# A change to a kernel

A Trainium2 kernel in raw Bass. Each change is traced through the code before it is run; then its result is given, and at the end why.

## The inputs

From the reference program:

~~~python
D_MODEL = 1024
BATCH = 1
SEQ = 1024
DEPTH = 1
DEC_BATCH = 8
DEC_SEQ = 4
PAST_LEN = 4096
PAGE_SIZE = 128
N_HEADS = 8
QK_NOPE = 64
QK_ROPE = 32
V_DIM = 64
Q_LORA = 384
KV_LORA = 256
CONV_DIM = 512
CONV_WIDTH = 31
D_FF = 2816
N_MEM = 256
MEM_HEADS = 4
MEM_HEAD_DIM = D_MODEL // MEM_HEADS
ROPE_BASE = 10000.0
EPS = 1e-6
QUERY_BLOCK = 128
NEG_INF = -1e30
ATTN_SCALE = (QK_NOPE + QK_ROPE) ** -0.5
MEM_SCALE = MEM_HEAD_DIM ** -0.5
D_IN = Q_LORA + KV_LORA + QK_ROPE + 2 * CONV_DIM
D_MIX = N_HEADS * V_DIM + CONV_DIM
kernel_name = 'hymba_mla_conformer_macaron_decoder_step'
~~~

The reference program's inputs, by name, type and shape:

~~~text
x_prompt: float32 [1, 1024, 1024]
x_sample: float32 [8, 4, 1024]
mem_prompt: float32 [1, 256, 1024]
cache_kv_latent: float32 [1, 320, 128, 256]
cache_k_rope: float32 [1, 320, 128, 32]
state_conv: float32 [1, 8, 30, 512]
cache_mem_k: float32 [1, 8, 256, 4, 256]
cache_mem_v: float32 [1, 8, 256, 4, 256]
page_table: int32 [8, 32]
ffn1_norm: float32 [1, 1024]
ffn1_w_gate: float32 [1, 1024, 2816]
ffn1_w_up: float32 [1, 1024, 2816]
ffn1_w_down: float32 [1, 2816, 1024]
mix_norm: float32 [1, 1024]
w_in: float32 [1, 1024, 1696]
q_norm: float32 [1, 384]
w_q_up: float32 [1, 384, 768]
kv_norm: float32 [1, 256]
w_k_up: float32 [1, 256, 8, 64]
w_v_up: float32 [1, 256, 8, 64]
conv_w: float32 [1, 31, 512]
conv_b: float32 [1, 512]
conv_ln_g: float32 [1, 512]
conv_ln_b: float32 [1, 512]
w_out: float32 [1, 1024, 1024]
cross_norm: float32 [1, 1024]
mem_norm: float32 [1, 1024]
w_cq: float32 [1, 1024, 1024]
w_mk: float32 [1, 1024, 1024]
w_mv: float32 [1, 1024, 1024]
w_co: float32 [1, 1024, 1024]
ffn2_norm: float32 [1, 1024]
ffn2_w_gate: float32 [1, 1024, 2816]
ffn2_w_up: float32 [1, 1024, 2816]
ffn2_w_down: float32 [1, 2816, 1024]
final_norm: float32 [1024]
~~~

## The kernel

This version passes the check below. Parts that the changes do not touch are left out, as marked.

~~~python
from contextlib import ExitStack
import numpy as np
import concourse.bass as bass
from concourse import mybir
F32 = mybir.dt.float32
F32R = mybir.dt.float32r
I32 = mybir.dt.int32
ALU = mybir.AluOpType
ACT = mybir.ActivationFunctionType
AX_X = mybir.AxisListType.X
P = 128
D_MODEL = 1024
SEQ = 1024
DEC_BATCH = 8
DEC_SEQ = 4
PAST_LEN = 4096
PAGE = 128
N_HEADS = 8
QK_NOPE = 64
QK_ROPE = 32
QK = QK_NOPE + QK_ROPE
V_DIM = 64
Q_LORA = 384
KV_LORA = 256
CONV_DIM = 512
CONV_WIDTH = 31
# ... lines 27 to 35 left out
NS = DEC_BATCH * DEC_SEQ
T = SEQ + NS
NTT = 3
TT = T // NTT
KC = D_MODEL // P
QT = SEQ // P
PAST = CONV_WIDTH - 1
# ... lines 43 to 52 left out
US = PAST + SEQ + DEC_BATCH * (PAST + DEC_SEQ)
U_S0 = PAST + SEQ
# ... lines 55 to 66 left out
G_LNG = 57
G_LNB = 61
N_G = 65
C_IDENT = 0
C_ONES = 128
C_CMASK = 256
C_ROT = 384
C_SEL = C_ROT + P
# ... lines 75 to 79 left out
C_SIN = C_COS + T
# ... lines 81 to 87 left out
    half = QK_ROPE // 2
# ... lines 89 to 108 left out
class Steps:
    def __init__(self, eng, sem):
        self.eng, self.sem, self.base, self.n, self.stack = eng, sem, 0, 0, []
    def mark(self, ins):
        ins.then_inc(self.sem, 1)
        self.n += 1
# ... lines 115 to 123 left out
def hybrid_layer(nc, a, o):
    ctx = ExitStack()
    with ctx:
        base0 = -(-nc.sbuf_base // 32) * 32
        limit = nc.sbuf_usable_end
        def at(name, shape, off, dt=F32):
            size = 4
            for s in shape[1:]:
                size *= s
            assert off + size <= limit, (name, off, size, limit)
            return nc.alloc_sbuf_tensor_at(name, shape, dt, offset=off)
        cur = [base0]
        def put(name, shape, dt=F32):
            off = cur[0]
# ... lines 138 to 142 left out
        x_off = cur[0]
# ... lines 144 to 152 left out
        gains = put("gains", [P, N_G])
        conv_w = put("conv_w", [P, 4, CONV_WIDTH])
        epsc = put("epsc", [P, 1])
# ... lines 156 to 159 left out
        c_s = put("c_s", [P, 2, NS])
        c_snat = put("c_snat", [P, KV_LORA])
        kr_s = put("kr_s", [P, NS])
        rest = cur[0]
        ident = const[:, C_IDENT:C_IDENT + P]
        ones = const[:, C_ONES:C_ONES + P]
        h_hi = at("h_hi", [P, KC, T], rest, F32R)
        h_lo = at("h_lo", [P, KC, T], rest + 4 * KC * T, F32R)
        h_end = rest + 8 * KC * T
        GMAX = max(FF_GROUPS)
        g_hi = at("g_hi", [P, GMAX, T], h_end, F32R)
        g_lo = at("g_lo", [P, GMAX, T], h_end + 4 * GMAX * T, F32R)
        tmp_ffn = h_end + 8 * GMAX * T
        x_in = at("x_in", [P, 2, D_MODEL], h_end)
# ... lines 174 to 183 stand in the diff
        nt_ffn = late_tiles("_ffn", tmp_ffn, tmp_ffn + 24 * TT, tmp_ffn + 36 * TT, tmp_ffn + 48 * TT)
        silu_t = at("silu_t", [P, NTT, TT], tmp_ffn)
        gated = at("gated", [P, NTT, TT], tmp_ffn + 12 * TT)
        z = at("z", [P, 6, T], h_end)
        z_end = h_end + 4 * 6 * T
        o_off = (limit - 4 * 9 * 512) // 32 * 32
# ... lines 190 to 202 stand in the diff
        st_in = at("st_in", [120, 2, CONV_DIM], x_off + 4 * 9 * (KV_LORA + QK_ROPE) + 4096)
# ... lines 204 to 220 stand in the diff
        SLOT = 4 * ROW_KEYS * KV_LORA
        kr_off = rest + SLOT
        c_off = [rest] + [kr_off + 8 * ROW_KEYS * QK_ROPE + n * SLOT for n in range(SLOTS - 1)]
        c_nat = [at("c_nat%d" % n, [P, ROW_KEYS, KV_LORA], off) for n, off in enumerate(c_off)]
        kr_nat = at("kr_nat", [P, 2, ROW_KEYS * QK_ROPE], kr_off)
# ... lines 226 to 274 left out
        ps = ctx.enter_context(nc.psum_tensor("ps", [P, 8, 512], F32))
# ... lines 276 to 284 left out
        x_landed = [sem("x_wq_and_ring0"), sem("x_wq_and_ring1")]
# ... lines 286 to 289 left out
        def product(pe, out, slot, c0, m, hi, lo, start, stop, first_of_unit=False):
# ... lines 291 to 295 left out
        gains_in_d, pages_in, aux_landed, rows_done = (
            sem(n) for n in ("gains_landed_and_ring", "pages_in_and_ring", "aux_landed", "rows_done"))
# ... lines 298 to 307 left out
            sem(n) for n in ("u_sig", "u_mul", "st_dve", "krot_mm_and_st_pe", "kr_done", "kvt_pe_krs_mm_and_cst_pe", "kvt_act",
                             "cst_act", "ns_done", "k_mm", "k_act", "v_mm", "v_dve"))
        st_pe, krs_mm, cs_mmx = (krot_mm, NTT), (kvt_pe, QT + 1), (kvt_pe, QT + 2)
# ... lines 311 to 313 left out
        x_moved, ropes_in, wq_split = sem("x_kept_and_back"), sem("ropes_in_and_ring"), sem("wq_split")
# ... lines 315 to 338 left out
        steps = Steps(nc.vector, chain)
# ... lines 340 to 362 left out
        sin = const[0:QK_ROPE, C_SIN:C_SIN + T]
        rot4 = const[:, C_ROT:C_ROT + P]
        rot = const[QK_NOPE:QK, C_ROT + QK_NOPE:C_ROT + QK]
        sel = const[QK_NOPE:QK, C_SEL:C_SEL + QK_ROPE]
        sel4 = const[QK_NOPE:QK, C_SEL:C_SEL + P]
        fold = const[:, C_FOLD:C_FOLD + P]
        ident_r = const[QK_NOPE:QK, C_IDENT + QK_NOPE:C_IDENT + QK]
        un_done = sem("un_done")
        uy_f = uy[:, :, :].rearrange("p a b -> p (a b)")
# ... lines 372 to 397 left out
        xo_hi, xo_lo = ([x[:, 0:4, SEQ:T].rearrange("p (h c) n -> p c h n", c=2) for x in pair]
                        for pair in ((h_hi, hx_hi), (h_lo, hx_lo)))
        norm_ends = [0, 0, 0]
# ... lines 401 to 491 stand in the diff
                                                         Norm.s_hi, Norm.s_lo)
            def __init__(self, g0, nt, hi, lo, early=True, split=True):
                self.g0, self.nt, self.rs, self.hi, self.lo, self.early = g0, nt, nt["rs"], hi, lo, early
                self.of, self.ot = norm_ends[:2]
                norm_ends[0] += KC * NTT
                norm_ends[1] += NTT
                if split:
                    self.splits_follow()
# ... lines 500 to 502 left out
            def split_done(self, tt, k=KC - 1):
                return self.s_lo, self.oh + (NTT * k + tt + 1 if self.early else KC * tt + k + 1)
# ... lines 505 to 545 left out
            def sum(self, pe, tt):
                pe.wait_ge(self.s_acc, self.of + NTT * (KC - 1) + tt + 1 if self.of else KC * (tt + 1))
                if tt >= 2:
                    pe.wait_ge(self.s_rt, self.ot + tt - 1)
                pe.matmul(ps[:, 6 + tt % 2, 0:TT], ones, self.nt["acc"][:, tt, :], start=True, stop=True).then_inc(self.s_ms, KC)
# ... lines 551 to 553 left out
            def root(self, act, tt):
                act.wait_ge(self.s_ms, self.of + KC * (tt + 1))
                if tt >= 2:
                    act.wait_ge(self.s_rs, self.ot + tt - 1)
                act.activation(self.nt["rt"][:, tt % 2, :], ps[:, 6 + tt % 2, 0:TT], ACT.Sqrt, bias=epsc[:, 0:1],
                               scale=1.0 / D_MODEL).then_inc(self.s_rt, 1)
# ... lines 560 to 565 left out
            def low(self, dve, tt, k):
                dve.wait_ge(self.s_hi, self.oh + (NTT * k + tt + 1 if self.early else KC * tt + k + 1))
                dve.scalar_tensor_tensor(
                    out=self.lo(k, tt * TT, TT), in0=x_res[:, k, tt * TT:(tt + 1) * TT],
                    scalar=gains[:, self.g0 + k:self.g0 + k + 1], in1=self.hi(k, tt * TT, TT).bitcast(F32),
                    op0=ALU.mult, op1=ALU.subtract).then_inc(self.s_lo, 1)
# ... lines 572 to 596 left out
            def __init__(self, nth, u0, norm, nxt, wg, wu, wd):
                self.u0, self.wg, self.wu, self.wd = u0, wg, wu, wd
                self.oc, self.od, self.nth = nth * self.CHUNKS, nth * self.DOWNS, nth
                self.norm, self.nxt = norm, nxt
# ... lines 601 to 667 left out
            def act(self, act):
                self.norm.roots(act)
                for r in range(FF_ROUNDS):
                    for gi, (c0, n) in enumerate(FF_SIZES):
                        with act.Fori(0, n) as c:
                            chunk = r * FF_SPAN + c0 + c
                            for tt in range(NTT):
                                act.wait_ge(self.gate_scaled, self.oc + NTT * chunk + tt + NTT + 1)
                                act.activation(silu_t[:, tt, :], silu_t[:, tt, :], ACT.Silu).then_inc(self.silu_done, 1)
                            for tt in range(NTT):
                                act.wait_ge(self.mul_done, self.oc + NTT * chunk + tt + NTT + 1)
                                act.activation(g_hi[:, bass.ds(c, 1), tt * TT:(tt + 1) * TT], gated[:, tt:tt + 1, :],
                                               ACT.Copy).then_inc(self.ghi_done, 1)
                for k in range(KC):
                    value = 2 * NTT + self.od + self.DOWNS - NTT * KC + NTT * k
                    if self.nth == 0:
                        self.nxt.taken_up(act, k, self.x_ready, value)
                        continue
                    for tt in range(NTT):
                        act.wait_ge(self.x_ready, value + tt + 1)
                        self.nxt.square(act, k, tt)
                    for tt in range(NTT):
                        x = x_res[:, k, tt * TT:(tt + 1) * TT]
                        act.wait_ge(self.nxt.s_sq, self.nxt.of + NTT * k + tt + 1)
                        act.activation(x, x, ACT.Copy, scale=gains[:, G_FINAL + k:G_FINAL + k + 1]).then_inc(y_gained[0], 1)
# ... lines 693 to 761 left out
        class OutProjection:
            mm_done, taken = sem("linear_mm"), sem("linear_taken")
            BLOCKS = 2 * KC
            def __init__(self, nth, name, u0, nxt, hi, lo):
                self.nxt, self.u0, self.o, self.hi, self.lo = nxt, u0, nth * NTT * self.BLOCKS, hi, lo
                self.w = a[name][0].rearrange("(k p) f -> p k f", p=P)
# ... lines 768 to 809 left out
            def act(self, act):
                for mb in range(KC):
                    self.nxt.taken_up(act, mb, self.taken, self.o + 2 * NTT + NTT * KC + NTT * mb)
# ... lines 813 to 822 left out
        ffn1_n = LateNorm(G_FFN1, nt_ffn, h_high, h_low, early=False)
        mix_n = LateNorm(G_MIX, nt_ffn, h_high, h_low)
# ... lines 825 to 835 stand in the diff
        fin_n = LateNorm(G_FINAL, nt_ffn, None, None, split=False)
        w_co = OutProjection(1, "w_co", U_CO, ffn2_n, hc_high, hc_low)
        ffn2 = FFN(1, U_FFN2, ffn2_n, fin_n, a["ffn2_w_gate"][0], a["ffn2_w_up"][0], a["ffn2_w_down"][0])
        TOK = [(t * P, P) for t in range(QT)] + [(SEQ, NS)]
# ... lines 840 to 842 left out
        def _(sp):
            sp.dma_start(const[:, :], a["const"]).then_inc(const_in, 16)
            for i, (c0, w) in enumerate(TOK):
                if i >= 2:
                    sp.wait_ge(xt_done, 2 * (i - 1))
                src = a["x_prompt"][0, c0:c0 + w, :] if i < QT else a["x_sample"].rearrange("b t d -> (b t) d")
# ... lines 849 to 866 left out
            for m, cols in enumerate([0, P, 2 * P, 3 * P, 4 * P, KR0]):
                sp.wait_ge(w_split, U_WIN + m - 1)
                sp.dma_start(dst[m % 2], wr[:, :, cols:cols + P]).then_inc(w_landed[m % 2], 16)
                if m == 1:
                    sp.wait_ge(*ffn1.done())
                    sp.dma_start(x_keep, x_res[:, :, :].rearrange("p k t -> p (k t)")).then_inc(x_moved, 16)
            with sp.Fori(0, 4) as j:
# ... lines 874 to 896 stand in the diff
            sp.wait_ge(cs_stored, 16 * CS_DMAS)
            sp.wait_ge(ropes_in, 16 * N_HEADS)
            for r in range(2):
                sp.wait_ge(rope_done, NTT * (r + 1))
                for n in range(4):
                    sp.dma_start(q_all[QK_NOPE:QK, 4 * r + n, :], qr_raw[n * QK_ROPE:(n + 1) * QK_ROPE, r, :]).then_inc(ropes_in, 16)
            sp.wait_ge(v_mm, QT)
            sp.dma_start(wk_raw, a["w_k_up"][0].rearrange("(k p) h d -> p k (h d)", p=P)).then_inc(aux_landed, 16)
            sp.wait_ge(ql_mm, 3)
            sp.dma_start(mem_in[:, :, :], a["mem_prompt"][0].rearrange("(t p) d -> p t d", p=P)).then_inc(aux_landed, 16)
# ... lines 907 to 937 left out
            def ring_load(g):
                b, c = g // 4, g % 4
                src = a["cache_mem_k" if c < 2 else "cache_mem_v"][0, b].rearrange("(t p) h d -> t p (h d)", p=P)[c % 2]
# ... lines 941 to 968 left out
        def _(pool):
# ... lines 970 to 977 left out
            def low_part(m, s, w=1024):
                pool.wait_ge(w_hi_done, 2 * m + s + 1)
                pool.tensor_tensor(w_lo[:, s, 0:w], w_raw[:, s, 0:w], w_hi[:, s, 0:w].bitcast(F32),
                                   ALU.subtract).then_inc(w_split, 1)
            pool.wait_ge(const_in, 16)
            split(0, 0, True)
            split(0, 1, True)
# ... lines 985 to 994 stand in the diff
                raw = raw.rearrange("p (h c) -> p h c", c=QK)
                parts = [(raw[:, :, c0:c1], *(x[:, k, N_HEADS * c0:N_HEADS * c1].rearrange("p (h c) -> p h c", h=N_HEADS)
                                             for x in (wq_hi, wq_lo))) for c0, c1 in ((0, QK_NOPE), (QK_NOPE, QK))]
                for src, hi, _ in parts:
                    pool.tensor_copy(hi, src).then_inc(wq_split, 1)
                for n, (src, hi, lo) in enumerate(parts):
                    pool.wait_ge(wq_split, 4 * k + n + 1)
                    pool.tensor_tensor(lo, src, hi.bitcast(F32), ALU.subtract).then_inc(wq_split, 1)
# ... lines 1003 to 1028 left out
        def _(pe):
# ... lines 1030 to 1048 left out
            def in_unit(m, s):
                pe.wait_ge(w_split, U_WIN + 2 * m + s + 1)
                for tt in range(NTT):
                    pe.wait_ge(z_dve, NTT * (2 * m + s) + tt + 1)
                    for k in range(KC):
                        mm = mix_n.product(pe, ps[:, NTT * s + tt, 0:TT], s, k, tt)
                    mm.then_inc(z_mm, 1)
            for s in range(2):
                in_unit(0, s)
                mix_n.sums_after(pe, s)
            with pe.Fori(1, 3) as m:
# ... lines 1060 to 1066 stand in the diff
                        if s == 0:
                            pe.wait_ge(z_dve, 8 * NTT - 4 + 4 * j + (1, 2, 4)[tt])
                        else:
                            pe.wait_ge(gate_rs, NTT * j + tt + 1)
                        for k in range(KC):
# ... lines 1072 to 1111 stand in the diff
                for k in range(2):
                    mm = product(pe, ps[:, i % 4, :], 0, k * 512 + (i // 2) * P, P,
# ... lines 1114 to 1121 stand in the diff
                for k in range(2):
                    hi, lo = (x[:, k, t * P:(t + 1) * P] for x in (ckv_hi, ckv_lo))
                    w = [x[:, 1, k * 512:(k + 1) * 512] for x in (w_hi, w_lo)]
                    mm = pe.matmul(ps[:, 4 + t % 2, :], hi, w[0], start=(k == 0), stop=False)
# ... lines 1126 to 1130 left out
            pe.wait_ge(*q_n.split_all())
            pe.wait_ge(k_act, 2 * N_HEADS)
            pe.wait_ge(v_dve, QT)
            pe.wait_ge(cs_act, 2)
            pe.wait_ge(wq_split, 12)
            def q_group(i):
                rope, n, tt = QG[i]
# ... lines 1138 to 1144 stand in the diff
                    pe.matmul(out, w[0], hi, start=(k == 0), stop=False)
                    pe.matmul(out, w[0], lo, start=False, stop=False)
                    mm = pe.matmul(out, w[1], hi, start=False, stop=(k == 2))
# ... lines 1148 to 1181 left out
            def values(i):
                t, hs = SETS[i]
                half, first, _ = half_of(i)
# ... lines 1185 to 1545 left out
        def _(act):
            for i, (c0, w) in enumerate(TOK):
                act.wait_ge(xt_done, 2 * i + 1)
                act.activation(x_res[:, 0:4, c0:c0 + w],
                               ps[:, 2 * (i % 2), :].rearrange("p (k n) -> p k n", k=4)[:, :, 0:w],
                               ACT.Copy).then_inc(xt_act, 1)
# ... lines 1552 to 1558 left out
                for k in range(KC):
                    ffn1_n.high(act, tt, k)
# ... lines 1561 to 1588 stand in the diff
                          a["state_conv"][0, :, DEC_SEQ:PAST, :].rearrange("b w c -> b (w c)")).then_inc(cs_stored, 16)
# ... lines 1590 to 1603 stand in the diff
                if rope:
                    act.activation(qr_raw[:, n, cols], ps[:, i % 6, 0:TT], ACT.Copy, scale=ATTN_SCALE).then_inc(q_ev, 1)
                    continue
                if n == 0 and tt == 0:
                    act.wait_ge(kv_stored, 16 * 4)
                    act.wait_ge(cs_stored, 16 * CS_DMAS)
                    act.wait_ge(st_dve, 8)
                    act.wait_ge(ropes_in, 16 * N_HEADS)
# ... lines 1612 to 1614 left out
            def exps(i):
# ... lines 1616 to 1619 left out
                for g in range(len(SETS[i][1])):
                    act.activation(p_t[:, i % 3, g * n:(g + 1) * n], set_scores(i)[:, g, :], ACT.Exp,
                                   bias=neg_max(i)[:, g:g + 1], scale=1.0).then_inc(exp_done, 1)
# ... lines 1623 to 1644 left out
            def d_exp(b, d):
# ... lines 1646 to 1649 left out
                if d < 2:
                    rows, out, src = P, p_soft[:, d * 512:(d + 1) * 512], ps[:, 4 + d, :]
                else:
                    rows, out, src = NS, p_soft[0:NS, 1024:1024 + NS], s_new[:, b, :]
# ... lines 1654 to 1820 left out
        def _(dve):
# ... lines 1822 to 1843 left out
            rs = mix_n.rs
            steps.mark(dve.memset(uy[:, 1:5, 0:PAST], 0.0))
            def z_scaled(m, s, tt):
                dve.wait_ge(z_mm, 2 * NTT * m + NTT * s + tt + 1)
                dve.tensor_tensor(z[:, bass.ds(2 * m + s, 1), tt * TT:(tt + 1) * TT], ps[:, NTT * s + tt:NTT * s + tt + 1, 0:TT],
                                  rs[:, tt:tt + 1, :], ALU.mult).then_inc(z_dve, 1)
# ... lines 1850 to 1854 left out
                    z_scaled(0, s, tt)
            with dve.Fori(1, 3) as m:
# ... lines 1857 to 1875 stand in the diff
                    dve.tensor_tensor(sig_t[:, tt, :], ps[:, NTT + tt, 0:TT], rs[:, tt, :], ALU.mult).then_inc(gate_rs, 1)
# ... lines 1877 to 1912 stand in the diff
            dve.tensor_scalar(rows[:, :], pages[:, :], float(ROWS), const[:, C_ROW:C_ROW + 1], ALU.mult,
                              ALU.add).then_inc(rows_done, 1)
# ... lines 1915 to 2226 left out
def kernel(**inputs):
# ... lines 2228 to 2236 left out
    a["const"] = nc.dram_tensor("in_const", (P, N_C), F32, kind="ExternalInput").ap()
# ... lines 2238 to 2241 left out
~~~

## The check

Each version is built for the chip and then run in the instruction-level simulator with its race detector on. The run must end, and the outputs must be finite and agree with the reference within bounds. A version can fail by a data race, a semaphore race, a deadlock, NaN or inf, wrong values, a read of memory that it has not written, or a refusal by the build. The simulator fills memory that was never written with NaN and refuses most reads of bytes that still belong to an earlier tile.

## Change 1, to the kernel above

~~~diff
--- before.py
+++ after.py
@@ -174,10 +174,6 @@
         vrows = at("vrows", [N_G, P], h_end + 8192)
         cwrows = at("cwrows", [CONV_WIDTH, CONV_DIM], h_end + 8192 + 512)
         y_out = at("y_out", [P, QT + 1, D_MODEL], rest)
-        def norm_tiles(tag, off):
-            sz = 4 * TT
-            return dict(sq=at("sq" + tag, [P, 4, TT], off), xn=at("xn" + tag, [P, 4, TT], off + 4 * sz),
-                        rt=at("rt" + tag, [P, 2, TT], off + 8 * sz), rs=at("rs" + tag, [P, 2, TT], off + 10 * sz))
         def late_tiles(tag, squares, factors, sums, roots):
             return dict(sq=at("sq" + tag, [P, NTT, TT], squares), rs=at("rs" + tag, [P, NTT, TT], factors),
                         acc=at("acc" + tag, [P, NTT, TT], sums), rt=at("rt" + tag, [P, 2, TT], roots))
@@ -190,13 +186,16 @@
         uy_off = o_off - 4 * 5 * US
         uy_off = uy_off // 32 * 32
         o_nat = at("o_nat", [P, QT + 1, N_HEADS * V_DIM], o_off)
-        nt_mix = norm_tiles("_mix", o_off)
+        nt_mix = dict(sq=at("sq_mix", [P, 3, TT], uy_off), rt=at("rt_mix", [P, 2, TT], o_off + 32 * TT), rs=at("rs_mix", [P, 2, TT], o_off + 40 * TT))
         uy = at("uy", [P, 5, US], uy_off)
         assert z_end <= uy_off, (z_end, uy_off)
+        XS = x_off + 4 * 9 * (KV_LORA + QK_ROPE) + 8704 + 4 * T
         cq_hi = at("cq_hi", [P, 3, T], rest, F32R)
-        cq_lo = at("cq_lo", [P, 3, T], rest + 12 * T, F32R)
-        ckv_hi = at("ckv_hi", [P, 2, T], rest + 24 * T, F32R)
-        ckv_lo = at("ckv_lo", [P, 2, T], rest + 32 * T, F32R)
+        cq_lo0 = at("cq_lo0", [P, T], rest + 12 * T, F32R)
+        cq_lo12 = at("cq_lo12", [P, 2, T], h_end + 4 * T, F32R)
+        ckv_hi = at("ckv_hi", [P, 2, T], XS, F32R)
+        ckv_lo = at("ckv_lo", [P, 2, T], h_end + 12 * T, F32R)
+        assert XS + 8 * T <= x_off + 4 * KC * T
         kv_stage = at("kv_stage", [P, QT + 1, KV_LORA], x_off)
         kr_stage = at("kr_stage", [P, QT + 1, QK_ROPE], x_off + 4 * 9 * KV_LORA)
         u_stage = at("u_stage", [NS, 2, CONV_DIM], x_off + 4 * 9 * (KV_LORA + QK_ROPE))
@@ -204,17 +203,19 @@
         u_new = at("u_new", [P, 4, NS], x_off + 4 * 9 * (KV_LORA + QK_ROPE) + 8192)
         kr_f = at("kr_f", [P, T], x_off + 4 * 9 * (KV_LORA + QK_ROPE) + 8704)
         q_all = at("q_all", [QK, N_HEADS, T], x_off)
-        v_all = at("v_all", [P, QT, N_HEADS, V_DIM + 1], rest + 40 * T)
-        v_end = rest + 40 * T + 4 * QT * N_HEADS * (V_DIM + 1)
+        v_all = at("v_all", [P, QT, N_HEADS, V_DIM + 1], rest + 20480)
+        v_end = rest + 20480 + 4 * QT * N_HEADS * (V_DIM + 1)
         k_all = at("k_all", [QK, N_HEADS, SEQ], v_end)
         assert v_end + 4 * N_HEADS * SEQ <= uy_off, (v_end, uy_off)
         wq_hi = at("wq_hi", [P, 3, N_HEADS * QK], o_off, F32R)
         wq_lo = at("wq_lo", [P, 3, N_HEADS * QK], o_off + 12 * N_HEADS * QK, F32R)
-        qr_raw = at("qr_raw", [P, 2, T], rest + 24 * T)
-        qr_rot = at("qr_rot", [P, 2, TT], rest + 32 * T)
-        p_t = at("p_t", [P, 3, SEQ], rest + 20480)
-        pt_t = at("pt_t", [P, 2, SEQ], rest + 32768)
-        assert 32768 + 8 * SEQ <= 40 * T
+        k_end = v_end + 4 * N_HEADS * SEQ
+        assert 16 * T <= 20480 and k_end <= h_end + 4 * T
+        qr_raw = at("qr_raw", [P, 2, T], h_end + 12 * T)
+        qr_rot = at("qr_rot", [P, 2, TT], h_end + 20 * T)
+        p_t = at("p_t", [P, 3, SEQ], -(-k_end // 32) * 32)
+        pt_t = at("pt_t", [P, 2, SEQ], -(-k_end // 32) * 32 + 12 * SEQ)
+        assert -(-k_end // 32) * 32 + 20 * SEQ <= uy_off and h_end + 20 * T + 8 * TT <= uy_off
         sig_t = at("sig_t", [P, NTT, TT], o_off)
         rope_t = at("rope_t", [P, TT], o_off + 12 * 4 * TT)
         assert 13 * 4 * TT <= 4 * 9 * 512
@@ -401,91 +402,68 @@
         class Norm:
             s_sq, s_ms, s_rt, s_rs, s_xn, s_hi, s_lo = (
                 sem("norm_" + s) for s in ("squares", "sums", "roots", "recips", "scaled", "hi", "lo"))
-            def __init__(self, n, width, g0, tiles, nt, src, hi=None, lo=None, inplace=None, ready=(), pool_low=False):
-                self.pool_low = pool_low
+            def __init__(self, n, width, g0, tiles, nt, src, hi, lo, by_plane, second):
+                self.second = second
                 self.n, self.width, self.g0, self.tiles, self.nt = n, width, g0, tiles, nt
-                self.src, self.hi, self.lo, self.inplace, self.ready = src, hi, lo, inplace, ready
+                self.src, self.hi, self.lo = src, hi, lo
                 self.of, self.ot, self.oh = norm_ends
                 norm_ends[0] += n * len(tiles)
                 norm_ends[1] += len(tiles)
-                norm_ends[2] += n * len(tiles) if hi else 0
-            def split_done(self, tt):
-                return self.s_lo, self.oh + (tt + 1) * self.n
+                norm_ends[2] += n * len(tiles)
+                self.split_order = ([(tt, k) for k in range(n) for tt in range(NTT)] if by_plane else
+                                    [(tt, k) for tt in range(NTT) for k in range(n)])
             def scaled_all(self):
                 return self.s_xn, self.of + self.n * len(self.tiles)
+            def split_planes(self, k):
+                return self.s_lo, self.oh + max(i for i, (_, kk) in enumerate(self.split_order) if kk <= k) + 1
             def split_all(self):
-                return self.split_done(len(self.tiles) - 1)
-            def xn(self, k, tt):
-                c0, w = self.tiles[tt]
-                if self.inplace:
-                    return self.inplace(k, c0, w)
-                return self.nt["xn"][:, (tt * self.n + k) % 4, 0:w]
+                return self.s_lo, self.oh + len(self.split_order)
             def squares(self, act, tt):
                 c0, w = self.tiles[tt]
                 for k in range(self.n):
+                    i = self.of + tt * self.n + k
+                    sq = tt * self.n + k
+                    if sq >= 3 or self.second:
+                        act.wait_ge(self.s_ms, max(i - 2, self.of))
+                    act.activation(self.nt["sq"][:, sq % 3, 0:w], self.src(k, c0, w), ACT.Square).then_inc(self.s_sq, 1)
+            def root(self, act, tt):
+                act.wait_ge(self.s_ms, self.of + (tt + 1) * self.n)
+                if tt >= 2 or self.second:
+                    act.wait_ge(self.s_rs, self.ot + max(tt - 1, 0))
+                w = self.tiles[tt][1]
+                act.activation(self.nt["rt"][:, tt % 2, 0:w], ps[:, 6 + tt % 2, 0:w], ACT.Sqrt,
+                               bias=epsc[:, 0:1], scale=1.0 / self.width).then_inc(self.s_rt, 1)
+            def highs(self, act):
+                for tt, k in self.split_order:
+                    c0, w = self.tiles[tt]
+                    act.wait_ge(self.s_xn, self.of + tt * self.n + k + 1)
+                    act.activation(self.hi(k, c0, w), self.src(k, c0, w), ACT.Copy).then_inc(self.s_hi, 1)
+            def sum(self, pe, tt):
+                w = self.tiles[tt][1]
+                if tt >= 2:
+                    pe.wait_ge(self.s_rt, self.ot + tt - 1)
+                for k in range(self.n):
                     i = tt * self.n + k
-                    if i >= 4:
-                        act.wait_ge(self.s_ms, self.of + i - 3)
-                    act.activation(self.nt["sq"][:, i % 4, 0:w], self.src(k, c0, w), ACT.Square).then_inc(self.s_sq, 1)
-            def act(self, act):
-                for s, v in self.ready:
-                    act.wait_ge(s, v)
-                self.squares(act, 0)
+                    pe.wait_ge(self.s_sq, self.of + i + 1)
+                    pe.matmul(ps[:, 6 + tt % 2, 0:w], ones, self.nt["sq"][:, i % 3, 0:w],
+                              start=(k == 0), stop=(k == self.n - 1)).then_inc(self.s_ms, 1)
+            def lows(self, pool):
+                for i, (tt, k) in enumerate(self.split_order):
+                    c0, w = self.tiles[tt]
+                    pool.wait_ge(self.s_hi, self.oh + i + 1)
+                    pool.tensor_tensor(self.lo(k, c0, w), self.src(k, c0, w), self.hi(k, c0, w).bitcast(F32),
+                                       ALU.subtract).then_inc(self.s_lo, 1)
+            def scale(self, dve):
                 for tt, (c0, w) in enumerate(self.tiles):
-                    act.wait_ge(self.s_ms, self.of + (tt + 1) * self.n)
-                    if tt >= 2:
-                        act.wait_ge(self.s_rs, self.ot + tt - 1)
-                    act.activation(self.nt["rt"][:, tt % 2, 0:w], ps[:, 6 + tt % 2, 0:w], ACT.Sqrt,
-                                   bias=epsc[:, 0:1], scale=1.0 / self.width).then_inc(self.s_rt, 1)
-                    if tt + 1 < len(self.tiles):
-                        self.squares(act, tt + 1)
-                    if self.hi:
-                        for k in range(self.n):
-                            act.wait_ge(self.s_xn, self.of + tt * self.n + k + 1)
-                            act.activation(self.hi(k, c0, w), self.xn(k, tt), ACT.Copy).then_inc(self.s_hi, 1)
-            def pe(self, pe):
-                for tt, (c0, w) in enumerate(self.tiles):
-                    if tt >= 2:
-                        pe.wait_ge(self.s_rt, self.ot + tt - 1)
-                    for k in range(self.n):
-                        i = tt * self.n + k
-                        pe.wait_ge(self.s_sq, self.of + i + 1)
-                        pe.matmul(ps[:, 6 + tt % 2, 0:w], ones, self.nt["sq"][:, i % 4, 0:w],
-                                  start=(k == 0), stop=(k == self.n - 1)).then_inc(self.s_ms, 1)
-            def low(self, eng, i):
-                tt, k = i // self.n, i % self.n
-                c0, w = self.tiles[tt]
-                eng.wait_ge(self.s_hi, self.oh + i + 1)
-                eng.tensor_tensor(self.lo(k, c0, w), self.xn(k, tt), self.hi(k, c0, w).bitcast(F32),
-                                  ALU.subtract).then_inc(self.s_lo, 1)
-            def pool(self, pool):
-                for i in range(len(self.tiles) * self.n):
-                    self.low(pool, i)
-            def dve(self, dve):
-                for s, v in self.ready:
-                    dve.wait_ge(s, v)
-                def low(i):
-                    self.low(dve, i)
-                for tt, (c0, w) in enumerate(self.tiles):
-                    if tt >= 2:
-                        dve.wait_ge(self.s_xn, self.of + (tt - 1) * self.n)
+                    if tt >= 2 or self.second:
+                        dve.wait_ge(self.s_xn, self.of + max(tt - 1, 0) * self.n)
                     dve.wait_ge(self.s_rt, self.ot + tt + 1)
                     dve.reciprocal(self.nt["rs"][:, tt % 2, 0:w], self.nt["rt"][:, tt % 2, 0:w]).then_inc(self.s_rs, 1)
                     dve.wait_ge(self.s_rs, self.ot + tt + 1)
                     for k in range(self.n):
-                        i = tt * self.n + k
-                        if self.hi and not self.pool_low and i >= 4:
-                            dve.wait_ge(self.s_lo, self.oh + i - 3)
-                        dve.scalar_tensor_tensor(
-                            out=self.xn(k, tt), in0=self.src(k, c0, w), scalar=gains[:, self.g0 + k:self.g0 + k + 1],
-                            in1=self.nt["rs"][:, tt % 2, 0:w], op0=ALU.mult, op1=ALU.mult).then_inc(self.s_xn, 1)
-                        if self.hi and not self.pool_low and i >= 2:
-                            low(i - 2)
-                if self.hi and not self.pool_low:
-                    total = len(self.tiles) * self.n
-                    low(total - 2)
-                    low(total - 1)
-                    dve.wait_ge(*self.split_all())
+                        y = self.src(k, c0, w)
+                        dve.scalar_tensor_tensor(out=y, in0=y, scalar=gains[:, self.g0 + k:self.g0 + k + 1],
+                                                 in1=self.nt["rs"][:, tt % 2, 0:w], op0=ALU.mult, op1=ALU.mult).then_inc(self.s_xn, 1)
         TILES = [(t * TT, TT) for t in range(NTT)]
         class LateNorm:
             s_sq, s_ms, s_rt, s_rs, s_acc, s_hi, s_lo = (Norm.s_sq, Norm.s_ms, Norm.s_rt, Norm.s_rs, Norm.s_xn,
@@ -825,11 +803,11 @@
         ffn1 = FFN(0, 0, ffn1_n, mix_n, a["ffn1_w_gate"][0], a["ffn1_w_up"][0], a["ffn1_w_down"][0])
         z_dve, z_mm, gate_rs = sem("z_dve"), sem("z_mm"), sem("conv_gate_scaled")
         kv_n = Norm(2, KV_LORA, G_KV, TILES, nt_mix, lambda k, c0, w: z[:, 3 + k, c0:c0 + w],
-                    lambda k, c0, w: ckv_hi[:, k, c0:c0 + w], lambda k, c0, w: ckv_lo[:, k, c0:c0 + w],
-                    inplace=lambda k, c0, w: z[:, 3 + k, c0:c0 + w], pool_low=True)
+                    lambda k, c0, w: ckv_hi[:, k, c0:c0 + w], lambda k, c0, w: ckv_lo[:, k, c0:c0 + w], False, False)
+        def cq_low(k, c0, w):
+            return cq_lo12[:, k - 1, c0:c0 + w] if k else cq_lo0[:, c0:c0 + w]
         q_n = Norm(3, Q_LORA, G_Q, TILES, nt_mix, lambda k, c0, w: z[:, k, c0:c0 + w],
-                   lambda k, c0, w: cq_hi[:, k, c0:c0 + w], lambda k, c0, w: cq_lo[:, k, c0:c0 + w],
-                   inplace=lambda k, c0, w: z[:, k, c0:c0 + w], pool_low=True)
+                   lambda k, c0, w: cq_hi[:, k, c0:c0 + w], cq_low, True, True)
         cross_n = LateNorm(G_CROSS, nt_cross, hc_high, hc_low)
         w_out = OutProjection(0, "w_out", U_OUT, cross_n, h_high, h_low)
         ffn2_n = LateNorm(G_FFN2, nt_ffn, h_high, h_low)
@@ -874,23 +852,21 @@
                 for s in range(2):
                     sp.wait_ge(w_split, U_WIN + 6 + 2 * j + s - 1)
                     sp.dma_start(dst[s], wr[:, :, bass.ds(j * P + A0 + s * CONV_DIM, P)]).then_inc(w_landed[s], 16)
+            sp.wait_ge(x_moved, 16)
+            sp.dma_start(st_in[:, :, :], a["state_conv"][0].rearrange("(a b) w c -> (b w) a c", a=2)).then_inc(aux_landed, 16)
             for s, name in enumerate(("w_k_up", "w_v_up")):
                 sp.wait_ge(w_split, U_KV + s - 1)
                 sp.dma_start(w_raw[:, s, :].rearrange("p (k f) -> p k f", k=2),
                              a[name][0].rearrange("(k p) h d -> p k (h d)", p=P)).then_inc(w_landed[s], 16)
-            sp.wait_ge(z_mm, 14 * NTT)
-            sp.wait_ge(x_moved, 16)
-            sp.dma_start(st_in[:, :, :], a["state_conv"][0].rearrange("(a b) w c -> (b w) a c", a=2)).then_inc(aux_landed, 16)
             for k in range(3):
                 if k < 2:
                     sp.wait_ge(w_split, U_KV + k + 1)
                 else:
                     sp.wait_ge(wq_split, 4)
                 sp.dma_start(w_raw[:, k % 2, 0:N_HEADS * QK], a["w_q_up"][0, k * P:(k + 1) * P, :]).then_inc(wq_landed[k % 2], 16)
+            sp.wait_ge(z_mm, 14 * NTT)
             sp.wait_ge(kr_done, NTT)
-            sp.wait_ge(ns_done, 3)
-            sp.wait_ge(kvt_act, 2 * (QT + 1))
-            sp.wait_ge(*q_n.split_all())
+            sp.wait_ge(*q_n.split_planes(0))
             for h in range(N_HEADS):
                 sp.dma_start(k_all[QK_NOPE:QK, h, :], kr_f[QK_NOPE:QK, 0:SEQ]).then_inc(ropes_in, 16)
             sp.wait_ge(kv_stored, 16 * 4)
@@ -985,10 +961,13 @@
             with pool.Fori(1, U_KV // 2) as m:
                 split(m, 0)
                 split(m, 1)
+            pool.wait_ge(kvt_pe, QT + 1)
+            pool.wait_ge(ns_done, 1)
+            kv_n.lows(pool)
             split(U_KV // 2, 0)
-            kv_n.pool(pool)
-            q_n.pool(pool)
+            q_n.lows(pool)
             split(U_KV // 2, 1)
+            pool.wait_ge(u_mul, 20)
             for k in range(3):
                 raw = w_raw[:, k % 2, 0:N_HEADS * QK]
                 pool.wait_ge(wq_landed[k % 2], WQ_LANDED[k % 2] + 16 * (k // 2 + 1))
@@ -1060,7 +1039,56 @@
                 for s in range(2):
                     in_unit(m, s)
             pe.wait_ge(z_dve, 8 * NTT)
-            with pe.Fori(0, 4) as j:
+            def keys_turned_rope(tt):
+                c0, w = TILES[tt]
+                if tt >= 2:
+                    pe.wait_ge(kr_done, tt - 1)
+                pe.matmul(ps[0:QK_ROPE, 6 + tt % 2, 0:w], rot, z[QK_NOPE:QK, 5, c0:c0 + w], start=True, stop=True).then_inc(krot_mm, 1)
+            def kv_turned(i):
+                c0, w = TOK[i]
+                if i == 0:
+                    pe.wait_ge(q_n.s_rt, q_n.ot + NTT)
+                    pe.wait_ge(*kv_n.scaled_all())
+                if i >= 2:
+                    pe.wait_ge(kvt_act, 2 * (i - 1))
+                for k in range(2):
+                    pe.transpose(ps[0:w, 6 + i % 2, k * P:(k + 1) * P], z[:, 3 + k, c0:c0 + w], ident)
+                pe.transpose(ps[0:w, 6 + i % 2, 256:256 + QK_ROPE], kr_f[QK_NOPE:QK, c0:c0 + w], ident_r).then_inc(kvt_pe, 1)
+            def state_turned(half):
+                pe.wait_ge(kvt_act, 2 * (QT + 1))
+                pe.wait_ge(aux_landed, 16)
+                if half:
+                    pe.wait_ge(ns_done, 3)
+                for k in range(4):
+                    mm = pe.transpose(ps[:, 6 + half, k * 120:(k + 1) * 120], st_in[:, half, k * P:(k + 1) * P],
+                                      ident[0:120, 0:120])
+                mm.then_inc(st_pe[0], 1)
+            def between(n):
+                if n == 0:
+                    keys_turned_rope(0)
+                    keys_turned_rope(1)
+                elif n == 2:
+                    keys_turned_rope(2)
+                elif n == 4:
+                    pe.wait_ge(kr_done, NTT)
+                    kv_n.sum(pe, 0)
+                    kv_n.sum(pe, 1)
+                elif n == 5:
+                    kv_n.sum(pe, 2)
+                elif n == 7:
+                    pe.wait_ge(kv_n.s_rt, kv_n.ot + NTT)
+                    q_n.sum(pe, 0)
+                    q_n.sum(pe, 1)
+                elif n == 8:
+                    q_n.sum(pe, 2)
+                elif 12 <= n <= 12 + QT:
+                    kv_turned(n - 12)
+                elif n == 21:
+                    pe.wait_ge(kvt_act, 2 * QT)
+                    pe.matmul(ps[0:QK_ROPE, 7, 0:NS], sel, kr_f[QK_NOPE:QK, SEQ:T], start=True, stop=True).then_inc(krs_mm[0], 1)
+                elif n >= 22:
+                    state_turned(n - 22)
+            for j in range(4):
                 for s in range(2):
                     pe.wait_ge(w_split, U_WIN + 6 + 2 * j + s + 1)
                     for tt in range(NTT):
@@ -1072,40 +1100,11 @@
                             mm = product(pe, ps[:, NTT * s + tt, 0:TT], s, k * P, P, h_hi[:, k, tt * TT:(tt + 1) * TT],
                                          h_lo[:, k, tt * TT:(tt + 1) * TT], k == 0, k == KC - 1, tt == 0 and k == 0)
                         mm.then_inc(z_mm, 1)
-            pe.wait_ge(u_mul, 20)
-            pe.wait_ge(u_sig, 15)
-            for tt, (c0, w) in enumerate(TILES):
-                pe.matmul(ps[0:QK_ROPE, 2 + tt, 0:w], rot, z[QK_NOPE:QK, 5, c0:c0 + w], start=True,
-                          stop=True).then_inc(krot_mm, 1)
-            kv_n.pe(pe)
-            q_n.pe(pe)
-            pe.wait_ge(aux_landed, 16)
-            for half in range(2):
-                for k in range(4):
-                    mm = pe.transpose(ps[:, half, k * 120:(k + 1) * 120], st_in[:, half, k * P:(k + 1) * P],
-                                      ident[0:120, 0:120])
-                mm.then_inc(st_pe[0], 1)
-            pe.wait_ge(st_dve, 8)
-            pe.wait_ge(kr_done, NTT)
-            pe.wait_ge(*kv_n.scaled_all())
-            for i, (c0, w) in enumerate(TOK):
-                if i >= 2:
-                    pe.wait_ge(kvt_act, 2 * (i - 1))
-                for k in range(2):
-                    pe.transpose(ps[0:w, i % 2, k * P:(k + 1) * P], z[:, 3 + k, c0:c0 + w], ident)
-                pe.transpose(ps[0:w, i % 2, 256:256 + QK_ROPE], kr_f[QK_NOPE:QK, c0:c0 + w], ident_r).then_inc(kvt_pe, 1)
-            pe.matmul(ps[0:QK_ROPE, 5, 0:NS], sel, kr_f[QK_NOPE:QK, SEQ:T], start=True, stop=True).then_inc(krs_mm[0], 1)
-            pe.wait_ge(q_n.s_rt, q_n.ot + NTT)
-            for k in range(4):
-                mm = pe.transpose(ps[0:PAST, 6, k * P:(k + 1) * P], uy[:, 1 + k, SEQ:SEQ + PAST], ident)
-            mm.then_inc(cs_mmx[0], 1)
-            pe.wait_ge(un_done, 4)
-            for k in range(4):
-                mm = pe.transpose(ps[0:NS, 7, k * P:(k + 1) * P], u_new[:, k, :], ident)
-            mm.then_inc(cs_mmx[0], 1)
+                        between(6 * j + 3 * s + tt)
+            pe.wait_ge(z_dve, 8 * NTT + 16)
+            pe.wait_ge(gate_rs, 5 * NTT)
             pe.wait_ge(*kv_n.split_all())
             pe.wait_ge(w_split, U_KV + 1)
-            pe.wait_ge(kvt_act, 2 * (QT + 1))
             for i in range(N_HEADS):
                 if i >= 4:
                     pe.wait_ge(k_act, 2 * (i - 3))
@@ -1114,8 +1113,16 @@
                                  ckv_hi[:, k, (i % 2) * 512:(i % 2 + 1) * 512],
                                  ckv_lo[:, k, (i % 2) * 512:(i % 2 + 1) * 512], k == 0, k == 1, i == 0 and k == 0)
                 mm.then_inc(k_mm, 1)
+            pe.wait_ge(u_mul, 20)
+            pe.wait_ge(st_dve, 8)
+            for k in range(4):
+                mm = pe.transpose(ps[0:PAST, 6, k * P:(k + 1) * P], uy[:, 1 + k, SEQ:SEQ + PAST], ident)
+            mm.then_inc(cs_mmx[0], 1)
+            pe.wait_ge(un_done, 4)
+            for k in range(4):
+                mm = pe.transpose(ps[0:NS, 7, k * P:(k + 1) * P], u_new[:, k, :], ident)
+            mm.then_inc(cs_mmx[0], 1)
             pe.wait_ge(w_split, U_KV + 2)
-            pe.wait_ge(ns_done, 3)
             for t in range(QT):
                 if t >= 2:
                     pe.wait_ge(v_dve, t - 1)
@@ -1138,7 +1145,7 @@
                 if i >= 6:
                     pe.wait_ge(q_ev, Q_EV[i - 5])
                 for k in range(3):
-                    hi, lo = (x[:, k, tt * TT:(tt + 1) * TT] for x in (cq_hi, cq_lo))
+                    hi, lo = cq_hi[:, k, tt * TT:(tt + 1) * TT], cq_low(k, tt * TT, TT)
                     c0 = N_HEADS * QK_NOPE + n * P if rope else n * P
                     w = [x[:, k, c0:c0 + P] for x in (wq_hi, wq_lo)]
                     out = ps[:, i % 6, 0:TT]
@@ -1561,28 +1568,56 @@
             ffn1.act(act)
             mix_n.roots(act)
             act.nop().then_inc(u_sig, NTT)
-            with act.Fori(0, 4) as j:
+            def sigmoids(j):
                 for tt in range(NTT):
                     act.wait_ge(gate_rs, NTT * j + tt + NTT + 1)
                     act.activation(sig_t[:, tt, :], sig_t[:, tt, :], ACT.Sigmoid).then_inc(u_sig, 1)
-            act.wait_ge(u_mul, 20)
+            def kv_taken(i):
+                c0, w = TOK[i]
+                act.wait_ge(kvt_pe, i + 1)
+                act.activation(kv_stage[0:w, i, :], ps[0:w, 6 + i % 2, 0:KV_LORA], ACT.Copy).then_inc(kvt_act, 1)
+                act.activation(kr_stage[0:w, i, :], ps[0:w, 6 + i % 2, 256:256 + QK_ROPE], ACT.Copy).then_inc(kvt_act, 1)
             act.wait_ge(z_dve, 8 * NTT)
-            kv_n.act(act)
-            q_n.act(act)
+            kv_n.squares(act, 0)
+            kv_n.squares(act, 1)
+            kv_n.root(act, 0)
+            kv_n.squares(act, 2)
+            kv_n.root(act, 1)
+            sigmoids(0)
+            kv_n.root(act, 2)
+            q_n.squares(act, 0)
+            q_n.squares(act, 1)
+            q_n.root(act, 0)
+            q_n.squares(act, 2)
+            q_n.root(act, 1)
+            sigmoids(1)
+            q_n.root(act, 2)
             act.wait_ge(x_moved, 16)
-            for i, (c0, w) in enumerate(TOK):
-                act.wait_ge(kvt_pe, i + 1)
-                act.activation(kv_stage[0:w, i, :], ps[0:w, i % 2, 0:KV_LORA], ACT.Copy).then_inc(kvt_act, 1)
-                act.activation(kr_stage[0:w, i, :], ps[0:w, i % 2, 256:256 + QK_ROPE], ACT.Copy).then_inc(kvt_act, 1)
-            act.wait_ge(cs_mmx[0], cs_mmx[1] + 1)
-            act.activation(u_stage[0:PAST, 0, :], ps[0:PAST, 6, :], ACT.Copy).then_inc(cs_act, 1)
-            act.wait_ge(cs_mmx[0], cs_mmx[1] + 2)
-            act.activation(u_stage[0:NS, 1, :], ps[0:NS, 7, :], ACT.Copy).then_inc(cs_act, 1)
+            kv_n.highs(act)
+            for i in range(5):
+                kv_taken(i)
+            sigmoids(2)
+            for i in range(5, QT + 1):
+                kv_taken(i)
+            sigmoids(3)
             act.wait_ge(kvt_act, 2 * (QT + 1))
             act.dma_start(o[2][0, 0].rearrange("(t p) c -> p t c", p=P), kv_stage[:, 0:QT, :]).then_inc(kv_stored, 16)
             act.dma_start(o[3][0, 0].rearrange("(t p) c -> p t c", p=P), kr_stage[:, 0:QT, :]).then_inc(kv_stored, 16)
             act.dma_start(o[7][0].rearrange("b t c -> (b t) c"), kv_stage[0:NS, QT, :]).then_inc(kv_stored, 16)
             act.dma_start(o[8][0].rearrange("b t c -> (b t) c"), kr_stage[0:NS, QT, :]).then_inc(kv_stored, 16)
+            act.wait_ge(z_mm, 14 * NTT)
+            q_n.highs(act)
+            for i in range(N_HEADS):
+                if i == N_HEADS - 2:
+                    act.wait_ge(*q_n.split_planes(0))
+                act.wait_ge(k_mm, i + 1)
+                for n in range(2):
+                    act.activation(k_all[0:QK_NOPE, i // 2 * 2 + n, (i % 2) * 512:(i % 2 + 1) * 512],
+                                   ps[n * QK_NOPE:(n + 1) * QK_NOPE, i % 4, :], ACT.Copy).then_inc(k_act, 1)
+            act.wait_ge(cs_mmx[0], cs_mmx[1] + 1)
+            act.activation(u_stage[0:PAST, 0, :], ps[0:PAST, 6, :], ACT.Copy).then_inc(cs_act, 1)
+            act.wait_ge(cs_mmx[0], cs_mmx[1] + 2)
+            act.activation(u_stage[0:NS, 1, :], ps[0:NS, 7, :], ACT.Copy).then_inc(cs_act, 1)
             act.wait_ge(cs_act, 2)
             act.dma_start(o[4][0, 0], u_stage[0:PAST, 0, :]).then_inc(cs_stored, 16)
             act.dma_start(o[9][0, :, 0:PAST - DEC_SEQ, :].rearrange("b w c -> b (w c)"),
@@ -1590,14 +1625,6 @@
             for b in range(DEC_BATCH):
                 act.dma_start(o[9][0, b, PAST - DEC_SEQ:PAST, :],
                               u_stage[b * DEC_SEQ:(b + 1) * DEC_SEQ, 1, :]).then_inc(cs_stored, 16)
-            act.wait_ge(ns_done, 3)
-            act.wait_ge(*q_n.split_all())
-            act.wait_ge(kr_done, NTT)
-            for i in range(N_HEADS):
-                act.wait_ge(k_mm, i + 1)
-                for n in range(2):
-                    act.activation(k_all[0:QK_NOPE, i // 2 * 2 + n, (i % 2) * 512:(i % 2 + 1) * 512],
-                                   ps[n * QK_NOPE:(n + 1) * QK_NOPE, i % 4, :], ACT.Copy).then_inc(k_act, 1)
             for i, (rope, n, tt) in enumerate(QG):
                 cols = slice(tt * TT, (tt + 1) * TT)
                 act.wait_ge(qp_mm, i + 1)
@@ -1857,19 +1884,20 @@
                 for s in range(2):
                     for tt in range(NTT):
                         z_scaled(m, s, tt)
-            with dve.Fori(0, 4) as j:
-                def conv_input(tt):
-                    n = min(TT, SEQ - tt * TT)
-                    parts = [(uy[:, bass.ds(j + 1, 1), PAST + tt * TT:PAST + tt * TT + n], lambda x: x[:, tt:tt + 1, 0:n])]
-                    if n < TT:
-                        parts.append((uy_f[:, bass.ds((j + 1) * US + U_S0, US - U_S0)].rearrange(
-                            "p (b w) -> p b w", b=DEC_BATCH)[:, :, PAST:PAST + DEC_SEQ],
-                            lambda x: x[:, tt, n:TT].rearrange("p (b w) -> p b w", b=DEC_BATCH)))
-                    return parts
+            def conv_input(j, tt):
+                n = min(TT, SEQ - tt * TT)
+                parts = [(uy[:, bass.ds(j + 1, 1), PAST + tt * TT:PAST + tt * TT + n], lambda x: x[:, tt:tt + 1, 0:n])]
+                if n < TT:
+                    parts.append((uy_f[:, bass.ds((j + 1) * US + U_S0, US - U_S0)].rearrange(
+                        "p (b w) -> p b w", b=DEC_BATCH)[:, :, PAST:PAST + DEC_SEQ],
+                        lambda x: x[:, tt, n:TT].rearrange("p (b w) -> p b w", b=DEC_BATCH)))
+                return parts
+            def conv_values(j):
                 for tt in range(NTT):
                     dve.wait_ge(z_mm, 6 * NTT + 2 * NTT * j + tt + 1)
-                    for u, cut in conv_input(tt):
+                    for u, cut in conv_input(j, tt):
                         dve.tensor_tensor(u, cut(ps), cut(rs), ALU.mult).then_inc(z_dve, 1)
+            def conv_gates(j):
                 for tt in range(NTT):
                     dve.wait_ge(z_mm, 6 * NTT + 2 * NTT * j + NTT + tt + 1)
                     dve.wait_ge(u_mul, 4 * j + (1, 2, 4)[tt])
@@ -1877,36 +1905,47 @@
                 dve.wait_ge(z_dve, 8 * NTT + 4 * (j + 1))
                 for tt in range(NTT):
                     dve.wait_ge(u_sig, NTT * j + tt + NTT + 1)
-                    for u, cut in conv_input(tt):
+                    for u, cut in conv_input(j, tt):
                         dve.tensor_tensor(u, u, cut(sig_t), ALU.mult).then_inc(u_mul, 1)
+            conv_values(0)
             dve.wait_ge(x_moved, 16)
             for tt, (c0, w) in enumerate(TILES):
                 dve.wait_ge(krot_mm, tt + 1)
                 if tt:
                     dve.wait_ge(kr_done, tt)
-                steps.mark(dve.tensor_tensor(rope_t[QK_NOPE:QK, 0:w], ps[0:QK_ROPE, 2 + tt, 0:w], sin[:, c0:c0 + w], ALU.mult))
+                steps.mark(dve.tensor_tensor(rope_t[QK_NOPE:QK, 0:w], ps[0:QK_ROPE, 6 + tt % 2, 0:w], sin[:, c0:c0 + w], ALU.mult))
                 x = z[QK_NOPE:QK, 5, c0:c0 + w]
                 steps.mark(dve.tensor_tensor(x, x, cos[:, c0:c0 + w], ALU.mult))
                 steps.wait()
                 dve.tensor_tensor(kr_f[QK_NOPE:QK, c0:c0 + w], x, rope_t[QK_NOPE:QK, 0:w], ALU.add).then_inc(kr_done, 1)
-            kv_n.dve(dve)
-            q_n.dve(dve)
+            conv_gates(0)
+            kv_n.scale(dve)
+            conv_values(1)
+            conv_gates(1)
+            q_n.scale(dve)
+            conv_values(2)
+            conv_gates(2)
+            conv_values(3)
+            dve.wait_ge(*kv_n.scaled_all())
+            dve.tensor_copy(c_s[:, :, :], z[:, 3:5, SEQ:T]).then_inc(ns_done, 1)
+            dve.wait_ge(kvt_act, 2 * (QT + 1))
+            dve.tensor_copy(c_snat[0:NS, :], kv_stage[0:NS, QT, :]).then_inc(ns_done, 1)
+            dve.wait_ge(krs_mm[0], krs_mm[1] + 1)
+            dve.tensor_copy(kr_s[0:QK_ROPE, :], ps[0:QK_ROPE, 7, 0:NS]).then_inc(ns_done, 1)
+            conv_gates(3)
             for half in range(2):
                 dve.wait_ge(st_pe[0], st_pe[1] + half + 1)
                 for k in range(4):
                     old = uy[:, 1 + k, U_S0:US].rearrange("p (b w) -> p b w", b=DEC_BATCH)[:, 4 * half:4 * half + 4, 0:PAST]
-                    dve.tensor_copy(old, ps[:, half, k * 120:(k + 1) * 120].rearrange("p (b w) -> p b w", b=4))\
+                    dve.tensor_copy(old, ps[:, 6 + half, k * 120:(k + 1) * 120].rearrange("p (b w) -> p b w", b=4))\
                        .then_inc(st_dve, 1)
             dve.wait_ge(u_mul, 20)
             for k in range(4):
                 new = uy[:, 1 + k, U_S0:US].rearrange("p (b w) -> p b w", b=DEC_BATCH)[:, :, PAST:]
                 dve.tensor_copy(u_new[:, k, :].rearrange("p (b w) -> p b w", b=DEC_BATCH), new).then_inc(un_done, 1)
-            dve.wait_ge(*kv_n.scaled_all())
-            dve.tensor_copy(c_s[:, :, :], z[:, 3:5, SEQ:T]).then_inc(ns_done, 1)
-            dve.wait_ge(kvt_act, 2 * (QT + 1))
-            dve.tensor_copy(c_snat[0:NS, :], kv_stage[0:NS, QT, :]).then_inc(ns_done, 1)
-            dve.wait_ge(krs_mm[0], krs_mm[1] + 1)
-            dve.tensor_copy(kr_s[0:QK_ROPE, :], ps[0:QK_ROPE, 5, 0:NS]).then_inc(ns_done, 1)
+            dve.wait_ge(st_dve, 8)
+            dve.wait_ge(un_done, 4)
+            dve.wait_ge(z_mm, 14 * NTT)
             steps.mark(dve.memset(v_all[:, :, :, V_DIM:V_DIM + 1], 1.0))
             dve.wait_ge(pages_in, 16 * HALF_PAGES)
             dve.wait_ge(const_in, 16)
~~~

### Trace

1. Hunks in order.
- Allocation: `norm_tiles` goes. `nt_mix` becomes three square slots at `uy_off` plus `rt_mix`/`rs_mix` in the `o_off` area. `cq_lo` splits into `cq_lo0` and `cq_lo12`. `ckv_hi` moves to `XS`; `ckv_lo` moves onto z. `v_all`, `k_all`, `p_t`, `pt_t`, `qr_raw`, `qr_rot` move.
- `Norm`: separate `squares`, `root`, `highs`, `sum`, `lows`, `scale`; three slots; a `second` flag; plane order.
- SP: the `st_in` load goes earlier; the rope copies to `k_all` wait on `split_planes(0)`.
- Pool: both `lows` are gated and interleaved with the weight splits; `u_mul` 20 precedes wq.
- PE: `between(n)` puts side work on banks 6 and 7 into the conv units. The cs transposes follow the key products.
- ACT and DVE: the loops over j are unrolled and interleaved with norm work.

2. Bytes. T=1056 and TT=352. `XS` = x_off+10368+8704+4224 = x_off+23296, exactly the end of `kr_f`. The end is x_off+31744, under 33792. Relative to rest: `cq_hi` 0..12672, `cq_lo0` ..16896, `v_all` 20480..37120, `k_all` 37120..69888, h_end 67584. The limit h_end+4T is 71808. `p_t` starts at 69888 plus at most alignment, and `pt_t` ends near 90368, below z_end 92928, which is at most `uy_off`. `qr_rot` ends at h_end+23936, inside z. The asserts hold.

3. The `o_off` area: `sig_t` 0..4224, `rt_mix` 11264..14080, `rs_mix` 14080..16896, `rope_t` 16896..18304. These are disjoint. Is `mix_n.rs`, still read by `conv_values`, under any of them? It sits at tmp_ffn+24*TT; FF_GROUPS and the base are in left-out lines, so this cannot be totalled. The hole 4224..11264 is large enough for its 4224 bytes. This stays a residual risk. The squares cover 4224 bytes of uy plane 0, while conv inputs use planes 1..4 and the memset starts at plane 1.

4. Square slots. kv has two planes: relative index 3 reuses slot 0 and waits s_ms of+1, the matmul that read index 0. For q, `max(i - 2, self.of)` makes the first three wait for all six kv sums; index 3 waits of+1. PE reads `i%3`, matching `sq%3`. For q, roots 0 and 1 wait for all kv reciprocals, and root 2 waits one q reciprocal. In `scale`, q tiles 0 and 1 wait all kv s_xn; tile 2 waits of+3. The rt and rs slots are covered.

5. First trips, j=0. z_mm after unit n is 19+n. PE needs z_dve 21, 22, 24, present after the six earlier units. n=0 puts ropes in banks 6 and 7; n=2 reuses bank 6 after kr_done 1. DVE does `conv_values(0)` (z_mm 19..21, z_dve to 28), then the rope, reaching kr_done 3. n=4 waits for that and runs sums 0 and 1. ACT squares index 3 needs only s_ms of+1. n=5 sum 2 waits one root, which ACT issued before `sigmoids(0)`. DVE gates(0) need z_mm 22..24 and u_sig 4..6. ACT supplies those before root 2, which waits for the first kv reciprocal issued after the gates. No cycle.

6. j=1. n=7 waits all kv roots, freeing banks 6 and 7, then q sums 0 and 1. n=8 waits q root 0, which needs the kv reciprocals. Units n=9..11 need gate_rs 4..6; gates(0) left it at 6. `sigmoids(1)` needs gate_rs 7..9, from z_mm 28..30. PE reaches those without q root 2. Then DVE scales q, and root 2 completes.

7. j=2 and 3. n=12 waits all q roots and kv scaled values, then transposes token 0 to bank 6. n=14 waits kvt_act 2, from ACT after `kv_n.highs`. n=18 waits 10, given by kv_taken(4). `sigmoids(2)` needs z_mm 36, incremented before between(17). n=19 waits 12, after those sigmoids. n=21 waits 16, so token 7 has left bank 7. n=22 waits 18 before bank 6. n=23 waits ns_done 3 before bank 7. DVE reaches ns_done 3 after `conv_values(3)` (z_mm 39) and before gates(3), so PE is not blocked by its own last unit.

8. Shared counters. kvt_pe takes 9 tokens, krs as 10, cs as 11 and 12. krot_mm takes 3 ropes, then 4 and 5 for the state. ns_done goes c_s, c_snat, kr_s, all on DVE. Each threshold names one increment in PE or DVE order.

9. In-place lows. `ckv_lo` is exactly z planes 3 and 4. Pool waits `kvt_pe, QT + 1` and `ns_done, 1`, so transposes and `c_s` have finished reading; each low waits its s_hi, so ACT has read that piece. Source and output addresses are equal element by element. q planes 1 and 2 are the same kind; plane 0 goes to `cq_lo0` on dead h_hi, because q highs follow z_mm 42 and the lows follow the highs.

10. Does `k_all` hit live data? Head 7 spans 65792..69888 and reaches z plane 0. SP waits `split_planes(0)`, whose max index is 2, so 3 lows. ACT waits the same at i=6, the first trip that writes head 7. Pool produces them after `split(U_KV // 2, 0)` and needs nothing from k_act, so no deadlock. Other heads lie in h, free after z_mm 42. `v_all` memset waits z_mm 42.

11. `st_in` early. It overwrites x_res after x_moved. SP has passed w_split U_WIN+12; reuse of weight slots puts earlier units, hence all mix splits, behind it, though the split's wait is left out. `ckv_hi` on x_res follows x_moved and z_dve 24.

12. Removed waits. ACT no longer waits ns_done 3 before q_all overwrites `kv_stage`; PE waited it at n=23, and q_all writes follow qp_mm. The key products enter banks 0..3 after z_dve 40 and gate_rs 15. Banks 6 and 7 for cs follow st_dve 8 and, for bank 7, un_done 4. The wq writes over `sig_t`, `rope_t` and `rs_mix` follow u_mul 20 and q lows. q_all over `ckv_hi` follows v_dve in PE order.

13. Attention tiles. `p_t` and `pt_t` cover `cq_lo12`, `qr_raw` and part of `qr_rot`. ACT has gone through all qp_mm, and scores need the roped queries. The old layout overlapped the same tenants. Some later cache slots now land on `v_all` or `k_all` where they landed on `p_t`/`pt_t`; the waits of those loads are left out. If one was tied only to a `pt_t` slot, a race could appear.

14. Weighing. No printed line yields a failure. The riskiest new access is Pool's in-place low on z planes 3 and 4, closed by `pool.wait_ge(kvt_pe, QT + 1)` with `pool.wait_ge(ns_done, 1)`. What remains is hidden: the place of `mix_n.rs` and the cache-slot waits, either of which would give a race or wrong values. A pass is the forecast.

Verdict before the run: it passes the check (chance of passing: 77 in 100).

### Result

The version passed the check. It also gave the right result on a Trainium2 chip.

## Why change 1 passed

A near version failed with a data race:

~~~text
RaceCondition: Single-core race (core 0)
WRITE(wq_hi_97) without proper synchronization with prior op READ(sig_t_103) which is DVE instruction #570, but this WRITE is only synchronized with DVE instructions through #569.
Prior Instruction I-14516 : DVE TensorTensor wait:S[u_sig]>=13 out=[dt.float32@uy_82_set+5334:[[6630, 128], [1, 352]]] in=[dt.float32@uy_82_set+5334:[[6630, 128], [1, 352]], dt.float32@sig_t_103_set:[[1056, 128], [1, 352]]] op=AluOpType.mult  update:S[u_mul]++1
Current Instruction I-1001 :  PL TensorCopy wait:S[x_wq_and_ring0]>=96 out=[dt.float32r@wq_hi_97_set:[[2304, 128], [1, 512]]] in=[dt.float32@w_raw_50_set:[[2048, 128], [96, 8], [1, 64]]]  update:S[wq_split]++1
~~~

From that version to this one:

~~~diff
--- before.py
+++ after.py
@@ -968,4 +968,5 @@
             q_n.lows(pool)
             split(U_KV // 2, 1)
+            pool.wait_ge(u_mul, 20)
             for k in range(3):
                 raw = w_raw[:, k % 2, 0:N_HEADS * QK]
~~~

The place most easily broken is the `o_off` area. `sig_t` starts at `o_off`, and so does `wq_hi`. `wq_hi` spans 9216 bytes and `sig_t` 4224, so Pool's first wq copies overwrite `sig_t`.

Before the change, ACT and PE both waited for `u_mul` 20 ahead of the norms, so Pool's lows, and hence wq, followed the last gate multiply. The change interleaves the norms with the conv units. Pool's `q_n.lows(pool)` now follows ACT's `q_n.highs(act)`, which comes after `sigmoids(3)`. That covers the gate scalings through `gate_rs` 15, but not the DVE multiplies that read `sig_t` afterwards.

In the near version, which differs only by `pool.wait_ge(u_mul, 20)`, the message names this pair. DVE #570 waits `u_sig` >= 13, which is `conv_gates(3)` with tt=0 (9+0+3+1). Pool's write of `wq_hi` is ordered only through #569, likely the last gate scaling.

`u_mul` starts at 4 and gains 4 per j, so 20 is reached only by the last multiply. The rule comes from the message: a write must be ordered after the prior read of the same bytes.

`rt_mix`, `rs_mix` and `rope_t` also lie under the wq tiles. Their last uses precede the q lows.

The trace in hindsight. The forecast was right. Step 12 decided it: "The wq writes over `sig_t`, `rope_t` and `rs_mix` follow u_mul 20 and q lows." It gave this one line and did not name the multiply at risk. It also left out `rt_mix`, at 11264..14080, inside `wq_lo` at 9216..18432; the q lows cover it. Step 14 ranked Pool's in-place low as riskiest, while the near version's failure was at `sig_t`. 

Steps 3 and 13 rested on left-out lines: the place of `mix_n.rs`, and the waits of the cache-slot loads. The pass settles both for the checker, and the correct chip result shows no harm there in that run. Step 11 also leaned on a left-out split wait; the pass raises no race there.

To carry over. When a full wait such as `u_mul` 20 is removed from the engines ahead of a norm so that work can interleave, list every tile sharing bytes with a later write, and check that the writer still waits for the last reader of each, not only for its last writer.
